# A change to a kernel

A Trainium2 kernel in Tile. Each change is traced through the code before it is run; then its result is given, and at the end why.

## The inputs

From the reference program:

~~~python
D_MODEL = 2048
BATCH = 1
SEQ = 256
DEPTH = 2
CHUNK = 64
Q_BLOCK = 128
HEAD_DIM = 128
N_HEADS = D_MODEL // HEAD_DIM
SB_HEADS = N_HEADS // 2
DIFF_HEADS = N_HEADS - SB_HEADS
SB_DIM = HEAD_DIM
DIFF_QK_DIM = HEAD_DIM // 2
DIFF_V_DIM = HEAD_DIM
ROT_DIM = DIFF_QK_DIM // 4
ROPE_THETA = 500000.0
SB_WIDTH = SB_HEADS * SB_DIM
DIFF_QK_WIDTH = DIFF_HEADS * 2 * DIFF_QK_DIM
DIFF_V_WIDTH = DIFF_HEADS * DIFF_V_DIM
MIX_WIDTH = SB_WIDTH + DIFF_V_WIDTH
IN_WIDTH = 3 * SB_WIDTH + 2 * DIFF_QK_WIDTH + DIFF_V_WIDTH
D_FF = (-(-8 * D_MODEL // 3) + 255) // 256 * 256
EPS = 1e-6
kernel_name = "stickbreak_diffattn_hybrid_encoder"
_drawn_inputs = setup_inputs
def setup_inputs(seed: int = 0) -> dict:
    key = jax.random.key(seed)
    ks = jax.random.split(key, 16)
    f32 = jnp.float32
    def nrm(k, shape, fan_in):
        return jax.random.normal(k, shape, f32) * (fan_in ** -0.5)
    def gain(k, shape):
        return 1.0 + 0.02 * jax.random.normal(k, shape, f32)
    return {
        "x": jax.random.normal(ks[0], (BATCH, SEQ, D_MODEL), f32),
        "w_in": nrm(ks[1], (DEPTH, D_MODEL, IN_WIDTH), D_MODEL),
        "w_o": nrm(ks[2], (DEPTH, MIX_WIDTH, D_MODEL), MIX_WIDTH),
        "sb_out_norm": gain(ks[3], (DEPTH, SB_HEADS, SB_DIM)),
        "diff_subln": gain(ks[4], (DEPTH, DIFF_HEADS, DIFF_V_DIM)),
        "lambda_q1": 0.1 * jax.random.normal(ks[5], (DEPTH, DIFF_QK_DIM), f32),
        "lambda_k1": 0.1 * jax.random.normal(ks[6], (DEPTH, DIFF_QK_DIM), f32),
        "lambda_q2": 0.1 * jax.random.normal(ks[7], (DEPTH, DIFF_QK_DIM), f32),
        "lambda_k2": 0.1 * jax.random.normal(ks[8], (DEPTH, DIFF_QK_DIM), f32),
        "pre_mix_norm": gain(ks[9], (DEPTH, D_MODEL)),
        "post_mix_norm": gain(ks[10], (DEPTH, D_MODEL)),
        "pre_ffn_norm": gain(ks[11], (DEPTH, D_MODEL)),
        "post_ffn_norm": gain(ks[12], (DEPTH, D_MODEL)),
        "w_gate": nrm(ks[13], (DEPTH, D_MODEL, D_FF), D_MODEL),
        "w_up": nrm(ks[14], (DEPTH, D_MODEL, D_FF), D_MODEL),
        "w_down": nrm(ks[15], (DEPTH, D_FF, D_MODEL), D_FF),
    }
def setup_inputs(seed=0):
    import zlib
    import numpy as np
    out = dict(_drawn_inputs(seed))
    spreads = {}
    factors = {'sb_out_norm': 3.381, 'diff_subln': 4.005, 'post_ffn_norm': 3.664}
    for name, (base, spread) in spreads.items():
        noise = np.random.default_rng([zlib.crc32(name.encode()), seed]).standard_normal(out[name].shape)
        drawn = base * np.exp(spread * noise) if base else spread * noise
        out[name] = __import__('jax').numpy.asarray(drawn.astype(out[name].dtype))
    for name, factor in factors.items():
        out[name] = (out[name] * factor).astype(out[name].dtype)
    return out
~~~

## The kernel

This version passes the check below. Parts that the changes do not touch are left out, as marked.

~~~python
import math
from contextlib import ExitStack, nullcontext
import concourse.bass as bass
import concourse.tile as tile
from concourse import mybir
from concourse._compat import with_exitstack
from concourse.masks import make_identity
F32 = mybir.dt.float32
F32R = mybir.dt.float32r
BF16 = mybir.dt.bfloat16
AF = mybir.ActivationFunctionType
ALU = mybir.AluOpType
AX = mybir.AxisListType
PSUM = bass.MemoryType.PSUM
P = 128
D = 2048
S = 256
L = 2
NT = S // P
KT = D // P
NH = 8
FF = 5632
CW = 512
EPS = 1e-6
NEG = -1e30
LOOKAHEAD = 4
# ... lines 27 to 32 stand in the diff
LAST_O = (3, 7)
O_SEVEN = (5, 6)
PAIRS = ((6, 8), (10, 7), (9, 0), (11, 2), (1, 3), (4, 5))
IN_SEVEN = (4, 5)
IN_ORDER = (0, 1, 4, 2, 5, 3, 6, 7)
IN_NOW = ((), IN_SEVEN, IN_SEVEN, IN_SEVEN, IN_SEVEN, ())
# ... lines 39 to 58 left out
FORESEEN_PER_LAYER = [(c, kp) for c in FORESEEN for kp in FORESEEN[c]]
# ... lines 60 to 63 left out
def weight_order():
    order = []
# ... lines 66 to 68 left out
    plan = []
    sevens, plain, own = set(), set(), set()
    for l in range(L):
# ... lines 72 to 78 left out
        order_o = [(c, kp) for kp in KP_O for c in (0, 1)]
        order_o += [(c, kp) for kp in LATE_O for c in (2, 3)] + [(c, kp) for c in (2, 3) for kp in LAST_O]
        lay["order_o"] = order_o
        for c, kp in order_o:
# ... lines 83 to 99 left out
def weights_laid_out(inputs):
    import numpy as np
    order = weight_order()[0]
    out = np.empty((len(order), P, 2 * CW), np.float32)
    for o, (name, l, kp, c) in zip(out, order):
# ... lines 105 to 132 left out
def kernel_body(
    ctx: ExitStack,
# ... lines 135 to 143 left out
    x_columns: bass.AP,
    gain_columns: bass.AP,
    weights_in_turn: bass.AP,
# ... lines 147 to 156 stand in the diff
        return ps.tile([P, CW], F32, tag="b", bufs=3, name=name)
    def last_bank(name):
        return ps.tile([P, CW], F32, tag="o", bufs=1, name=name)
    def four_banks(odd, names):
        makers = (bank, bank, bank, last_bank) if odd else (acc_bank,) * 4
        return [make(n) for make, n in zip(makers, names)]
    order, plan, sevens, plain, own = weight_order()
    stream = [weights_in_turn[i].rearrange("p (k n) -> p k n", k=2) for i in range(len(order))]
# ... lines 165 to 196 left out
        return tc.issue_after(next(load.ins for j, load in reversed(usual) if j <= i - LEAD))
    sums = {}
    foreseen, found, thirds = {}, {}, []
    def foresee(l):
        jobs = [plan[l]["up"][c, kp] for c, kp in FORESEEN_PER_LAYER]
        tiles = {}
# ... lines 203 to 210 left out
        for n, i in enumerate(jobs):
            tiles[i] = [x_pool[0].tile([P, 2, CW], F32, tag="W", bufs=2 * len(jobs), name=f"{q}{i}") for q in ("Gf", "Tf")]
# ... lines 213 to 249 left out
    def mixed_weights(i):
        g, u = raws[i - 1], raws[i]
        hi = wpool.tile([P, 2, CW], F32R, tag="hi", bufs=6, name=f"hi{i}")
        lo = wpool.tile([P, 2, CW], F32R, tag="lo", bufs=6, name=f"lo{i}")
        if i in own:
            th = wpool.tile([P, 2, CW], F32R, tag="hi", bufs=6, name=f"Th{i}")
            tl = wpool.tile([P, 2, CW], F32R, tag="lo", bufs=6, name=f"Tl{i}")
# ... lines 257 to 292 left out
            hi = wpool.tile([P, 2, CW], F32R, tag="hi", bufs=6, name=f"hi{i}")
            nc.scalar.activation(hi, raw, AF.Copy)
            lo = wpool.tile([P, 2, CW], F32R, tag="lo", bufs=6, name=f"lo{i}")
# ... lines 296 to 311 left out
    def weights(i, ahead):
        feed(i + 1 + ahead)
        return ready[i]
# ... lines 315 to 326 left out
        cols = slice(h * D // 2, (h + 1) * D // 2)
# ... lines 328 to 334 left out
    rooms = ctx.enter_context(tc.tile_pool(name="rooms", bufs=4, side="right", reuse_waits="tile"))
# ... lines 336 to 340 left out
    def new_x_pool(nm):
        if x_pool[0] is not None:
            x_pool[0].release()
        x_pool[0] = tc.alloc_tile_pool(name=nm, bufs=1, side="right", reuse_waits="tile")
        return x_pool[0]
    new_x_pool("x0")
    idle = wpool.tile([P, CW], BF16, tag="lo", bufs=6, name="idle")
# ... lines 348 to 376 left out
    def lambdas():
# ... lines 378 to 392 left out
        for l in range(L):
# ... lines 394 to 396 left out
            for q in range(2):
                col = lamsign[:, l, 2 * q + 1 : 2 * q + 2]
# ... lines 399 to 420 left out
    def transposed(t, g0, tiles, cols=range(4)):
        for cg in cols:
            pb = acc_bank(f"xT_ps{t}_{cg}")
            for j in range(4):
                k = cg * 4 + j
                nc.tensor.transpose(pb[:, j * P : (j + 1) * P], x_part(t, k * P, P), ident)
            for j in range(4):
                k = cg * 4 + j
                rounded = nc.scalar.activation(
                    tiles[k][:, 0, t * P : (t + 1) * P], pb[:, j * P : (j + 1) * P], AF.Copy, scale=gains[:, g0 + k : g0 + k + 1]
                )
            for j in range(4):
                k = cg * 4 + j
                rest = nc.vector.scalar_tensor_tensor(
                    out=tiles[k][:, 1, t * P : (t + 1) * P],
                    in0=pb[:, j * P : (j + 1) * P],
                    scalar=gains[:, g0 + k : g0 + k + 1],
                    in1=tiles[k][:, 0, t * P : (t + 1) * P].bitcast(F32),
                    op0=ALU.mult,
# ... lines 440 to 445 stand in the diff
        ss = small.tile([P, 1], F32, tag="ssx", name=f"ssx_{nm}_{t}")
        part = small.tile([P, 4], F32, tag="ssp", name=f"ssp_{nm}_{t}")
        for h in range(4):
            if parts is None:
                junk = pool.tile([P, CW], F32, tag="t2", name=f"junk_{nm}_{t}_{h}")
                nc.scalar.activation(junk, x_part(t, h * CW, CW), AF.Square, accum_out=part[:, h : h + 1])
            else:
                nc.scalar.activation(parts[h], parts[h], AF.Square, accum_out=part[:, h : h + 1])
        nc.vector.tensor_reduce(out=ss, in_=part, axis=AX.X, op=ALU.add)
# ... lines 455 to 474 left out
    def tick():
        clock[0] += 1
        for e in list(running):
            if e[0] <= clock[0]:
                try:
                    n = next(e[1])
                    e[0] = clock[0] + (PACE if n is None else n)
                except StopIteration:
                    running.remove(e)
# ... lines 484 to 501 stand in the diff
        if c % 2 == 0:
            mg[t, c // 2] = pool.tile([P, 2, CW], F32, tag="qk", bufs=4, name=f"mg_{nm}_{t}_{c}")
        m = mg[t, c // 2][:, c % 2, :]
        nc.vector.tensor_tensor(out=m, in0=acc, in1=gpost[:, c * CW : (c + 1) * CW], op=ALU.mult)
    def evac_sum(pool, acc, mg, ssm, gpost, c, t, nm, summed=False):
        m = mg[t, c // 2][:, c % 2, :]
        if summed:
            junk = pool.tile([P, CW], F32, tag="t2", name=f"jm_{nm}_{t}_{c}")
            nc.scalar.activation(junk, acc, AF.Square, accum_out=ssm[t][:, c : c + 1])
            nc.vector.tensor_tensor(out=m, in0=acc, in1=gpost[:, c * CW : (c + 1) * CW], op=ALU.mult)
            return
        nc.vector.tensor_tensor(out=m, in0=acc, in1=m, op=shared_sign(t, c % 2))
        junk = pool.tile([P, CW], F32, tag="t2", name=f"jm_{nm}_{t}_{c}")
        nc.scalar.activation(junk, m, AF.Square, accum_out=ssm[t][:, c : c + 1])
        nc.vector.tensor_tensor(out=m, in0=m, in1=gpost[:, c * CW : (c + 1) * CW], op=ALU.mult)
    def rescale(mg, ssm, t, nm, then=None, newest=None):
        halves = newest is not None
        tot = small.tile([P, 6], F32, tag="tot", name=f"tot_{nm}_{t}")
        three, most, half, ms, u, r = (tot[:, j : j + 1] for j in range(6))
        fourth = ssm[t][:, 3:4]
        nc.vector.tensor_reduce(out=three, in_=ssm[t][:, 0:3], axis=AX.X, op=ALU.add)
        nc.vector.tensor_scalar(out=most, in0=three, scalar1=1.0 / D, scalar2=EPS, op0=ALU.mult, op1=ALU.add)
        nc.vector.tensor_scalar(out=half, in0=three, scalar1=-0.5 / D, scalar2=-0.5 * EPS, op0=ALU.mult, op1=ALU.add)
        nc.scalar.activation(u, fourth, AF.Ln, scale=1.0 / D, bias=most)
        nc.scalar.activation(r, u, AF.Exp, scale=-0.5)
        nc.vector.tensor_scalar(out=ms, in0=fourth, scalar1=-0.5 / D, scalar2=half, op0=ALU.mult, op1=ALU.add)
        newton(r, u, ms)
# ... lines 529 to 535 stand in the diff
            nc.tensor.matmul(xb, turned, mg[t, 0][:, 0, :], start=False, stop=True)
        for c in range(4):
            if halves and c == 0:
                continue
            if halves and c == 3:
                for a in (0, CW // 2):
                    sl = x_part(t, c * CW + a, CW // 2)
                    nc.vector.scalar_tensor_tensor(
                        out=sl, in0=mg[t, 1][:, 1, a : a + CW // 2], scalar=r, in1=sl, op0=ALU.mult, op1=ALU.add
                    )
                    nc.sync.dma_start(ov[t][:, c * CW + a : c * CW + a + CW // 2], sl)
                continue
            sl = x_part(t, c * CW, CW)
            nc.vector.scalar_tensor_tensor(
                out=sl, in0=mg[t, c // 2][:, c % 2, :], scalar=r, in1=sl, op0=ALU.mult, op1=ALU.add
            )
            if then is not None:
                then(t, c)
        if halves:
            nc.scalar.copy(first, xb)
            nc.scalar.dma_start(ov[t][:, 0:CW], first)
    def store(t, c):
        cols = slice(c * CW, (c + 1) * CW)
        nc.sync.dma_start(ov[t][:, cols], x_part(t, c * CW, CW))
    def norm_pair(pool, ob, mix, mixed, h0, gcol, nm):
# ... lines 561 to 576 left out
        if nm[0] == "d":
            both = early_room([P, 2, 2, S], f"mix_{nm}", F32R)
        for j in range(2):
            mix[h0 + j] = both[:, j] if nm[0] == "d" else pool.tile([P, 2, S], F32R, tag="mixs", bufs=NH, name=f"mix_{nm}_{j}")
# ... lines 581 to 596 left out
    def attend(pool, kind, l, g, st, mix, mixed):
        for hp in range(2):
# ... lines 599 to 604 left out
            for j in range(2):
                cols = slice((2 * hp + j) * P, (2 * hp + j + 1) * P)
# ... lines 607 to 614 left out
            g0 = (64 if kind == "sb" else 80) + l * NH + h0
# ... lines 616 to 672 left out
    def diff_weights(pool, l, g, st, j):
        q, k = st["q"], st["k"]
        for hp in range(2):
# ... lines 676 to 737 left out
            if hp not in st["pT"]:
                st["pT"][hp] = pool.tile([P, 2 * (S + P)], F32, tag="w", bufs=3, name=f"pT_{l}_{g}_{hp}")
            w = st["pT"][hp]
# ... lines 741 to 743 left out
            st["w"][hp, j] = tuple(wj[:, b * P : (b + 1) * P] for b in range(3))
        st["scored"] += 1
    def rotate(pool, tok, t, nm):
# ... lines 747 to 750 left out
            return rope_sb[:, t, a:b].unsqueeze(1).to_broadcast([P, NH, b - a])
        eng = nc.gpsimd
        eng.tensor_tensor(out=ra, in0=v16, in1=table(0, 16), op=ALU.mult)
# ... lines 754 to 759 stand in the diff
            kp = len(xr)
            xr.append(pool.tile([P, 2, S], F32, tag="tok", name=f"xr{kp}"))
            nc.sync.dma_start(xr[kp], x_columns[:, 2 * kp : 2 * kp + 2, :])
        opened = []
        def split(k):
            g, src = gains[:, k : k + 1], xr[k // 2][:, k % 2, :]
            if k == 0:
                with tc.high_priority(offset=URGENT):
                    opened.append(nc.vector.tensor_scalar(out=xT[k][:, 0, :], in0=src, scalar1=g, scalar2=None, op0=ALU.mult))
            else:
                nc.scalar.activation(xT[k][:, 0, :], src, AF.Copy, scale=g)
            nc.vector.scalar_tensor_tensor(
                out=xT[k][:, 1, :], in0=src, scalar=g, in1=xT[k][:, 0, :].bitcast(F32), op0=ALU.mult, op1=ALU.subtract
# ... lines 773 to 777 left out
        both = []
# ... lines 779 to 781 left out
                wpool.tile([P, 2, CW], F32R, tag="hi", bufs=6, name=f"hi{i}"),
                wpool.tile([P, 2, CW], F32R, tag="lo", bufs=6, name=f"lo{i}"),
            ))
            raws.append(both[i][0])
        for kk in range(2):
# ... lines 787 to 790 left out
        for kk in range(2):
            split(kk)
            for raw, hi, lo in both:
                nc.scalar.activation(hi[:, kk, :], raw[:, kk, :], AF.Copy)
                with tc.issue_after(opened[0].ins):
                    nc.vector.tensor_tensor(out=lo[:, kk, :], in0=raw[:, kk, :], in1=hi[:, kk, :].bitcast(F32), op=ALU.subtract)
        for i in range(2):
            ready[i] = both[i][1:]
        fed[0] = 2
        for kp in range(KT // 2):
            if kp:
                split(2 * kp)
                split(2 * kp + 1)
# ... lines 804 to 811 stand in the diff
                next(stats)
            if kp >= 4 and kp - 4 < len(IN_SEVEN):
                sums_of(IN_SEVEN[kp - 4])
    def first_stats(pool, rs):
        parts = []
        for t in range(NT):
            for h in range(0, 4, 2):
                both = early_room([P, 2, CW], f"x0_{t}_{h}")
                for j in (h, h + 1):
                    parts.append(both[:, j - h, :])
                    nc.sync.dma_start(parts[-1], xv[t][:, j * CW : (j + 1) * CW])
                if t == 1 and h == 2:
                    late_constants(pool)
                    rs += [inv_rms(u, pool, "in0", parts[4 * u : 4 * u + 4]) for u in range(NT)]
                    scales(rs)
                yield
    def scales(rs):
        for t in range(NT):
# ... lines 830 to 843 stand in the diff
            st = tiles[2 * kp + kk]
            nc.vector.tensor_tensor(out=f[:, kk, :], in0=st[:, 0, :].bitcast(F32), in1=st[:, 1, :].bitcast(F32), op=ALU.add)
        return token_sums(pool, spool, bufs, f[:, 0, 0:P], f[:, 1, 0:P], f[:, 0, P:S], f[:, 1, P:S], f"{nm}_{kp}", **kw)
    def mixer_in(pool, l, rs, xT, mix, mixed):
# ... lines 848 to 850 left out
        def sums_of(kp):
            forms[kp] = pair_forms(pool, pool.sums, len(IN_SEVEN), xT, kp, f"in{l}")
        for n, cc in enumerate(PAIRS):
            banks = four_banks(n == 0, [f"in{l}_{c}_{t}" for t in range(NT) for c in cc])
            mine = IN_NOW[n]
            w, toks = None, {}
            def settle(t):
                with tc.high_priority(offset=URGENT):
                    for col, c in enumerate(cc):
# ... lines 860 to 864 left out
                        st = heads.setdefault((kind // 3, g), {"w": {}, "pT": {}, "scored": 0})
                        if kind in (2, 5):
                            if t == 0:
                                st["half"] = pool.tile([P, NT, CW], F32, tag="v", bufs=2, name=f"v{l}_{c}")
# ... lines 869 to 878 left out
            def flip(c, toks):
                kind, g = divmod(c, 2)
                st = heads[kind // 3, g]
                before = {(0, 0): (1, 0), (0, 1): (1, 1)}.get((kind // 3, g))
# ... lines 883 to 895 left out
                if "qdone" in st and "kdone" in st:
                    if kind < 3:
                        start(stick_weights(pool, l, g, st))
                        start(attend(pool, "sb", l, g, st, mix, mixed))
                    else:
                        for j in range(2):
                            start(diff_weights(pool, l, g, st, j), 1 + 3 * j)
                        start(attend(pool, "df", l, g, st, mix, mixed))
            if n == 0 and l == 0:
                opening(pool, banks, xT, first_stats(pool, rs), sums_of, settle)
                start(lambdas())
            else:
                kps = IN_ORDER if n else tuple(range(KT // 2))
                extra = None
                burst[0] = clock[0] + 4 * kps.index(mine[0]) if mine and n else None
                for j, kp in enumerate(kps):
                    first, last = j == 0, j == len(kps) - 1
                    if n == 0 and 2 <= j < 2 + len(IN_SEVEN):
                        sums_of(IN_SEVEN[j - 2])
                    if n == 0 and 3 <= j < 7:
                        put_away(f"in{l}", j - 3)
                    if kp in mine:
                        if extra is None:
                            assert math.inf not in taken
                            extra = four_banks(True, [f"{q}_in{l}_{n}" for q in ("p1", "p6", "p7", "q5")])
                        seven_in(banks, extra, forms[kp], xT, l, cc, kp, kp == mine[0], kp == mine[-1])
                        if kp == mine[-1]:
                            burst[:] = None, clock[0] + SETTLE
                            w = pool.tile([P, 4, CW], F32, tag="gpost", bufs=1, name=f"w{l}_{n}")
                            with tc.high_priority(offset=URGENT):
                                shared_part(extra, [w[:, i, :] for i in range(4)])
                            if n + 1 < len(PAIRS) and IN_NOW[n + 1]:
                                burst[0] = clock[0] + 4 * (len(kps) - 1 - j) + 4 * IN_ORDER.index(IN_NOW[n + 1][0])
                            else:
# ... lines 930 to 940 stand in the diff
                            eight_in(banks, xT, l, cc, kp, (t,), first, last)
                            if last:
                                settle(t)
                    else:
                        eight_in(banks, xT, l, cc, kp, range(NT), first, last)
                    if j == 0 and n == len(PAIRS) - 1:
                        xs[:] = [[late_room([P, D // 2], f"x{l}_{t}_{h}") for h in range(2)] for t in range(NT)]
# ... lines 948 to 951 left out
            for c in cc:
                if c // 2 not in (2, 5):
                    start(flip(c, toks), wait if c // 2 < 3 else wait + 18)
                    wait += 3
    def seven_in(banks, extra, sums, xT, l, cc, kp, first, last):
        hi, lo = weights(plan[l]["in"][cc[0], kp], LOOKAHEAD)
        m = weights(plan[l]["in"][cc[1], kp], LOOKAHEAD)
        seven_products(banks, extra, sums, *pair_blocks(xT, kp), hi, lo, m, first, last)
    def pair_blocks(tiles, kp):
        e, o = tiles[2 * kp], tiles[2 * kp + 1]
        return (e[:, 0, 0:P], e[:, 1, 0:P]), (o[:, 0, 0:P], o[:, 1, 0:P]), (o[:, 0, P:S], o[:, 1, P:S])
    def load_gain(pool, v, nm, gp=None):
        if gp is None:
            gp = pool.tile([P, D], F32, tag="gpost", bufs=1, name=f"gpost_{nm}")
# ... lines 966 to 978 stand in the diff
        nc.vector.tensor_tensor(out=s[:, 1, :], in0=s[:, 0, :], in1=a11, op=ALU.subtract)
        nc.vector.tensor_tensor(out=s[:, 2, :], in0=a11, in1=a21, op=ALU.subtract)
        nc.vector.tensor_tensor(out=s[:, 3, :], in0=a12, in1=s[:, 1, :], op=ALU.subtract)
        if spool is None:
            both = late_room([P, 2, 4, P], f"ss{nm}", F32R)
            sh, sl = both[:, 0], both[:, 1]
        else:
            sh = spool.tile([P, 4, P], F32R, tag=tags[0], bufs=bufs, name=f"sh{nm}")
            sl = spool.tile([P, 4, P], F32R, tag=tags[1], bufs=bufs, name=f"sl{nm}")
        nc.scalar.activation(sh, s, AF.Copy)
        nc.vector.tensor_tensor(out=sl, in0=s, in1=sh.bitcast(F32), op=ALU.subtract)
        return [(sh[:, j, :], sl[:, j, :]) for j in range(4)]
    def seven_products(banks, extra, sums, a11, a12, a22, hi, lo, m, first, last):
# ... lines 992 to 1013 left out
    def shared_sign(t, col):
        return ALU.subtract if (t, col) == (1, 0) else ALU.add
    xT = None
    for l in range(L):
        pool = Rooms(tc, f"att{l}")
        if l == 0:
            xT = x_tiles("xT0")
# ... lines 1021 to 1023 left out
        mix, mixed = {}, set()
        mixer_in(pool, l, rs, xT, mix, mixed)
        new_x_pool(f"ahead{l}")
        start(foresee(l), AHEAD_AT)
# ... lines 1028 to 1043 stand in the diff
        open_sums[0] = True
# ... lines 1045 to 1052 stand in the diff
            hi, lo = weights(i, LOOKAHEAD)
            m = weights(j, LOOKAHEAD)
            seven_products(got, extra, forms[kp], *pair_blocks(mix, kp), hi, lo, m, kp == O_SEVEN[0], kp == O_SEVEN[-1])
            if kp == O_SEVEN[-1]:
                for t in range(NT):
                    mg[t, 1] = pool.tile([P, 2, CW], F32, tag="qk", bufs=4, name=f"mg_o{l}_{t}_1")
                shared_part(extra, [mg[t, 1][:, h, :] for t in range(NT) for h in range(2)])
                for c in (2, 3):
                    nc.vector.tensor_tensor(out=accs[c, 1], in0=accs[c, 1], in1=mg[1, 1][:, c - 2, :], op=shared_sign(1, c - 2))
        assert all(plan[l]["up"][at] in foreseen for at in FORESEEN_PER_LAYER)
        new_x_pool(f"xF{l}")
# ... lines 1064 to 1086 stand in the diff
        pool = tc.alloc_tile_pool(name=f"ffn{l}", bufs=5, reuse_waits="tile")
        gu = tc.alloc_tile_pool(name=f"gu{l}", bufs=1, reuse_waits="tile")
        mix_pool[0] = gu
        for tag, bufs, shape in (("sh", len(SEVEN), [P, 4, P]), ("sl", len(SEVEN), [P, 4, P]), ("G", 3, [P, 2, CW]), ("T", 4, [P, 2, CW])):
            gu.tile(shape, F32, tag=tag, bufs=bufs, name=f"place_{tag}{l}")
        mix_raw[:] = gu, 3, 4, plan[l]["down"][0, 0]
        act = []
        forms = {}
        def pair_sums(kp):
            f = pool.tile([P, 2, S], F32, tag="t2", name=f"f{l}_{kp}")
            for kk in range(2):
# ... lines 1098 to 1112 stand in the diff
            e, o = xT[2 * kp], xT[2 * kp + 1]
            a11, a12, a22 = (e[:, 0, 0:P], e[:, 1, 0:P]), (o[:, 0, 0:P], o[:, 1, 0:P]), (o[:, 0, P:S], o[:, 1, P:S])
            seven_products(banks, extra, forms[kp], a11, a12, a22, hi, lo, m, first, last)
        for c in range(FF // CW):
            banks = four_banks(1 - c % 2, [f"c{q}_{l}_{c}" for q in ("11", "12", "21", "22")])
# ... lines 1118 to 1136 stand in the diff
                seven(banks, extra, c, kp, kp == mine[0], kp == mine[-1])
                if kp == mine[-1]:
                    w = [pool.tile([P, CW], F32, tag="t2", name=f"w{j}_{l}_{c}") for j in range(4)]
                    held[:] = shared_part(extra, w), 2
            if c < 4:
                at = early_room([P, 4, S], f"act{l}_{c}")
            elif c < FF // CW - 4:
                at = pool.tile([P, 4, S], F32, tag="act", bufs=FF // CW - 8, name=f"act{l}_{c}")
            else:
                at = late_room([P, 4, S], f"act{l}_{c}")
            act.append(at)
            sg = [w[0], w[2]]
            for t, u in ((0, w[1]), (1, w[3])):
                nc.vector.tensor_tensor(out=sg[t], in0=banks[2 * t], in1=sg[t], op=shared_sign(t, 0))
# ... lines 1151 to 1163 left out
        dn = tc.alloc_tile_pool(name=f"dn{l}", bufs=4, reuse_waits="tile")
        mix_raw[:] = dn, 3, 3, plan[l]["down"][3, FF // P // 2 - 1] + 1
        exp_ln_tables()
        gpost = load_gain(dn, post_ffn_norm[l], f"ffn{l}")
        mg = {}
        ssm = [small.tile([P, 4], F32, tag="ssm", name=f"ssm_d{l}_{t}") for t in range(NT)]
        nkp = FF // P // 2
        for half in range(2):
            split, forms = {}, {}
            mine = DOWN_SEVEN[half]
            def prep(kp):
                if kp in split or kp >= nkp:
                    return
                src = act[kp // 2][:, 2 * (kp % 2) : 2 * (kp % 2) + 2, :]
                jh = dn.tile([P, 2, S], F32R, tag="jh", bufs=4, name=f"jh{l}_{half}_{kp}")
                nc.scalar.activation(jh, src, AF.Copy)
                jl = dn.tile([P, 2, S], F32R, tag="jl", bufs=4, name=f"jl{l}_{half}_{kp}")
                nc.vector.tensor_tensor(out=jl, in0=src, in1=jh.bitcast(F32), op=ALU.subtract)
                split[kp] = (jh, jl)
                if kp in mine:
                    a11, a12, a21, a22 = src[:, 0, 0:P], src[:, 1, 0:P], src[:, 0, P:S], src[:, 1, P:S]
                    forms[kp] = token_sums(pool, mix_pool[0], 2, a11, a12, a21, a22, f"{l}_{half}_{kp}")
# ... lines 1186 to 1207 stand in the diff
                jh, jl = split[kp]
                a11, a12, a22 = ((jh[:, kk, cols], jl[:, kk, cols]) for kk, cols in ((0, slice(0, P)), (1, slice(0, P)), (1, slice(P, S))))
                hi, lo = weights(plan[l]["down"][cc[0], kp], LOOKAHEAD)
                m = weights(plan[l]["down"][cc[1], kp], LOOKAHEAD)
                seven_products(got, extra, forms[kp], a11, a12, a22, hi, lo, m, kp == mine[0], kp == mine[-1])
            tail = TAIL if half == 1 else 0
            open_sums[0] = half == 1 and l + 1 == L
            for kp in range(nkp - tail):
# ... lines 1216 to 1222 left out
                if kp not in mine:
                    down(kp, range(NT))
                    continue
# ... lines 1226 to 1228 left out
                if kp == mine[-1]:
                    for t in range(NT):
                        mg[t, half] = dn.tile([P, 2, CW], F32, tag="qk", bufs=4, name=f"mg_d{l}_{t}_{half}")
                    held[:] = shared_part(extra, [mg[t, half][:, j, :] for t in range(NT) for j in range(2)]), 2
                    if open_sums[0]:
                        for c in cc:
                            nc.vector.tensor_tensor(out=accs[c, 1], in0=accs[c, 1], in1=mg[1, half][:, c % 2, :], op=shared_sign(1, c % 2))
            if half == 1:
                xT = None
# ... lines 1238 to 1264 stand in the diff
            x_pool[0].release()
        dn.release()
        pool.release()
# ... lines 1268 to 1271 left out
_OUTS = [((1, 256, 2048), "float32")]
def _columns(inputs):
    import numpy as np
    x = np.asarray(inputs["x"]).reshape(S, KT, P).transpose(2, 1, 0)
# ... lines 1276 to 1283 left out
def kernel(**inputs):
# ... lines 1285 to 1303 left out
    got = tuple(r.results[0][f"out_{i}_dram"] for i in range(len(_OUTS)))
    return got[0]
~~~

## The check

Each version is built for the chip and then run in the instruction-level simulator with its race detector on. The run must end, and the outputs must be finite and agree with the reference within bounds. A version can fail by a data race, a semaphore race, a deadlock, NaN or inf, wrong values, a read of memory that it has not written, or a refusal by the build. The simulator fills memory that was never written with NaN and refuses most reads of bytes that still belong to an earlier tile. Tile gives a tile its slot at its first write; tiles of one tag take their slots in the order in which the code first writes them, while other ready work may be reordered; a deadlock over slots is found when the kernel is built.

## Change 1, to the kernel above

~~~diff
--- before.py
+++ after.py
@@ -27,6 +27,7 @@
 PACE = 2
 DEFER_ACT = 7
 URGENT = 50
+FIRST = 250
 TAIL = 3
 KP_O = (4, 5, 6, 7, 0, 1, 2, 3)
 LATE_O = (4, 5, 0, 1, 6, 2)
@@ -147,10 +148,45 @@
     out: bass.AP,
 ):
     nc = tc.nc
+    ctx.enter_context(tc.manual_schedule(engines={mybir.EngineType.PE}))
     const = ctx.enter_context(tc.tile_pool(name="const", bufs=1))
     small = ctx.enter_context(tc.tile_pool(name="small", bufs=4))
     wpool = ctx.enter_context(tc.tile_pool(name="wpool", bufs=1))
     ps = ctx.enter_context(tc.tile_pool(name="ps", bufs=1, space=PSUM))
+    open_sums = [False]
+    def mm(out, stat, moving, start, stop):
+        return nc.tensor.matmul(out, stat, moving, start=start, stop=stop, skip_group_check=open_sums[0])
+    def product(a, stat, moving, first, last):
+        sh, sl = stat
+        hi, lo = moving
+        mm(a, sl, hi, first, False)
+        mm(a, sh, hi, False, False)
+        return mm(a, sh, lo, False, last)
+    def two_products(banks, stat, ws, kk, first, last, rest_first=True):
+        sh, sl = stat
+        his, los = ([w[j][:, kk, :] for w in ws] for j in range(2))
+        jobs = [(sl, his)], [(sh, his), (sh, los)]
+        jobs = jobs[0] + jobs[1] if rest_first else jobs[1] + jobs[0]
+        for n, (st, moving) in enumerate(jobs):
+            for a, w in zip(banks, moving):
+                mm(a, st, w, first and n == 0, last and n == 2)
+    def pair_of(tiles, kp):
+        def stat(kk, t):
+            st = tiles[2 * kp + kk]
+            return st[:, 0, t * P : (t + 1) * P], st[:, 1, t * P : (t + 1) * P]
+        return stat
+    def eight(banks, ws, stat, toks, first, last):
+        for kk in range(2):
+            for t in toks:
+                tick()
+                two_products(banks[2 * t : 2 * t + 2], stat(kk, t), ws, kk, first and kk == 0, last and kk == 1)
+    def first_three(banks, ws, stats, column, before):
+        sixes = [(t, j, kk) for t in range(NT) for j in range(3) for kk in range(2)]
+        for n, (t, j, kk) in enumerate(sixes):
+            for at in before.get(n, ()):
+                column(*at)
+            tick()
+            two_products(banks[2 * t : 2 * t + 2], stats[j](kk, t), ws[j], kk, (j, kk) == (0, 0), False)
     def acc_bank(name):
         return ps.tile([P, CW], F32, tag="acc", bufs=4, name=name)
     def bank(name):
@@ -440,6 +476,11 @@
                     op1=ALU.subtract,
                 )
         return rounded, rest
+    def column_of(g0, tiles):
+        def column(t, cg):
+            with tc.high_priority(offset=FIRST):
+                transposed(t, g0, tiles, cols=(cg,))
+        return column
     def x_tiles(nm):
         return [x_pool[0].tile([P, 2, S], F32R, tag="xT", bufs=KT, name=f"{nm}_{k}") for k in range(KT)]
     def inv_rms(t, pool, nm, parts=None):
@@ -484,18 +525,10 @@
     def run_until(done):
         while not done():
             tick()
-    def unit(accs, stat, i, kp, toks, first, last, ahead=LOOKAHEAD):
-        hi, lo = weights(i, ahead)
-        for kk in range(2):
-            tick()
-            k = 2 * kp + kk
-            for t in toks:
-                st = stat[k]
-                sh, sl = st[:, 0, t * P : (t + 1) * P], st[:, 1, t * P : (t + 1) * P]
-                a = accs[t]
-                nc.tensor.matmul(a, sh, hi[:, kk, :], start=first and kk == 0, stop=False, skip_group_check=open_sums[0])
-                nc.tensor.matmul(a, sh, lo[:, kk, :], start=False, stop=False, skip_group_check=open_sums[0])
-                nc.tensor.matmul(a, sl, hi[:, kk, :], start=False, stop=last and kk == 1, skip_group_check=open_sums[0])
+    def unit(acc, stat, i, kp, t, last, kks=range(2)):
+        hi, lo = weights(i, 0)
+        for kk in kks:
+            product(acc, pair_of(stat, kp)(kk, t), (hi[:, kk, :], lo[:, kk, :]), False, last and kk == 1)
     def evac_chunk(pool, acc, mg, ssm, gpost, c, t, nm):
         junk = pool.tile([P, CW], F32, tag="t2", name=f"jm_{nm}_{t}_{c}")
         nc.scalar.activation(junk, acc, AF.Square, accum_out=ssm[t][:, c : c + 1])
@@ -529,7 +562,7 @@
         if halves:
             xb = acc_bank(f"xb_{nm}")
             first = x_part(t, 0, CW)
-            with tc.issue_after(newest[0].ins):
+            with tc.issue_after(newest.ins):
                 nc.tensor.matmul(xb, ident, first, start=True, stop=False)
             turned = pool.tile([P, P], F32, tag="t2", name=f"r_{nm}")
             nc.scalar.activation(turned, ident, AF.Copy, scale=r)
@@ -754,6 +787,23 @@
         eng.tensor_tensor(out=rb[:, :, 0:8], in0=v16[:, :, 8:16], in1=table(16, 24), op=ALU.mult)
         eng.tensor_tensor(out=rb[:, :, 8:16], in0=v16[:, :, 0:8], in1=table(24, 32), op=ALU.mult)
         eng.tensor_tensor(out=v16, in0=ra, in1=rb, op=ALU.add)
+    def first_pair(accs, xT, both):
+        tick()
+        tick()
+        stat = pair_of(xT, 0)
+        hi, lo = ([b[j][:, 0, :] for b in both] for j in (1, 2))
+        for t, col in ((0, 0), (0, 1), (1, 0), (1, 1)):
+            mm(accs[2 * t + col], stat(0, t)[0], hi[col], True, False)
+        for col in range(2):
+            mm(accs[col], stat(0, 0)[0], lo[col], False, False)
+            mm(accs[col], stat(0, 0)[1], hi[col], False, False)
+            mm(accs[2 + col], stat(0, 1)[1], hi[col], False, False)
+            mm(accs[2 + col], stat(0, 1)[0], lo[col], False, False)
+        tick()
+        tick()
+        ws = [b[1:] for b in both]
+        for t in range(NT):
+            two_products(accs[2 * t : 2 * t + 2], stat(1, t), ws, 1, False, False)
     def opening(pool, accs, xT, stats, sums_of, settle):
         xr = []
         def load():
@@ -804,8 +854,11 @@
             if kp + 2 < KT // 2:
                 load()
                 fetch(2 * kp + 6)
+            if kp == 0:
+                first_pair(accs, xT, both)
+                continue
             for part in ((0,), (1,)) if kp == KT // 2 - 1 else (range(NT),):
-                eight_in(accs, xT, 0, PAIRS[0], kp, part, kp == 0, kp == KT // 2 - 1, 0)
+                eight_in(accs, xT, 0, PAIRS[0], kp, part, False, kp == KT // 2 - 1, 0)
                 if kp == KT // 2 - 1:
                     settle(part[0])
             if 3 <= kp < 7:
@@ -830,14 +883,7 @@
             nc.vector.tensor_scalar_mul(rs[t][:, 1:2], rs[t][:, 0:1], 1.0 / math.sqrt(P))
             nc.vector.tensor_scalar_mul(rs[t][:, 2:3], rs[t][:, 0:1], 1.0 / 8.0)
     def eight_in(accs, xT, l, cc, kp, toks, first, last, ahead=LOOKAHEAD):
-        ws = [weights(plan[l]["in"][c, kp], ahead) for c in cc]
-        for kk in range(2):
-            for t in toks:
-                tick()
-                st = xT[2 * kp + kk]
-                stat = (st[:, 0, t * P : (t + 1) * P], st[:, 1, t * P : (t + 1) * P])
-                for col, (hi, lo) in enumerate(ws):
-                    product(accs[2 * t + col], stat, (hi[:, kk, :], lo[:, kk, :]), first and kk == 0, last and kk == 1)
+        eight(accs, [weights(plan[l]["in"][c, kp], ahead) for c in cc], pair_of(xT, kp), toks, first, last)
     def pair_forms(pool, spool, bufs, tiles, kp, nm, **kw):
         f = pool.tile([P, 2, S], F32, tag="t2", name=f"f{nm}_{kp}")
         for kk in range(2):
@@ -930,11 +976,15 @@
                                 pool.end_of_sums()
                                 mix_pool[0] = pool
                         continue
-                    if n == 0 and j < 2:
-                        if j == 0:
-                            for t in range(NT):
-                                for kp in kps[:2]:
-                                    eight_in(banks, xT, l, cc, kp, (t,), kp == kps[0], False)
+                    if n == 0 and j < 3:
+                        if j == 2:
+                            first_three(
+                                banks,
+                                [[weights(plan[l]["in"][c, k], LOOKAHEAD) for c in cc] for k in kps[:3]],
+                                [pair_of(xT, k) for k in kps[:3]],
+                                column_of(l * KT, xT),
+                                {3: ((0, 2),), 5: ((0, 3),), 6: ((1, 0), (1, 1)), 8: ((1, 2),), 9: ((1, 3),)},
+                            )
                         continue
                     if first or last:
                         for t in range(NT):
@@ -966,13 +1016,6 @@
         with in_turn():
             nc.sync.dma_start(gp, v.partition_broadcast(P))
         return gp
-    open_sums = [False]
-    def product(a, stat, moving, first, last):
-        sh, sl = stat
-        hi, lo = moving
-        nc.tensor.matmul(a, sh, hi, start=first, stop=False, skip_group_check=open_sums[0])
-        nc.tensor.matmul(a, sh, lo, start=False, stop=False, skip_group_check=open_sums[0])
-        nc.tensor.matmul(a, sl, hi, start=False, stop=last, skip_group_check=open_sums[0])
     def token_sums(pool, spool, bufs, a11, a12, a21, a22, nm, tags=("sh", "sl")):
         s = pool.tile([P, 4, P], F32, tag="t2", name=f"s{nm}")
         nc.vector.tensor_tensor(out=s[:, 0, :], in0=a21, in1=a22, op=ALU.add)
@@ -1028,16 +1071,18 @@
         gpost = load_gain(pool, post_mix_norm[l], f"mix{l}")
         mg = {}
         ssm = [small.tile([P, 4], F32, tag="ssm", name=f"ssm_o{l}_{t}") for t in range(NT)]
-        accs = {(c, t): acc_bank(f"o{l}_{c}_{t}") for c in (0, 1) for t in range(NT)}
+        got = [acc_bank(f"o{l}_{c}_{t}") for t in range(NT) for c in (0, 1)]
         forms = {}
-        for n, (c, kp) in enumerate(plan[l]["order_o"][:16]):
+        for n, kp in enumerate(KP_O):
             run_until(lambda: mixed >= {2 * kp, 2 * kp + 1})
-            unit({t: accs[c, t] for t in range(NT)}, mix, plan[l]["o"][c, kp], kp, range(NT), kp == KP_O[0], kp == KP_O[-1])
-            if kp == KP_O[-1]:
-                for t in range(NT):
-                    evac_chunk(pool, accs[c, t], mg, ssm, gpost, c, t, f"o{l}")
-            if n in (9, 11):
-                kp = O_SEVEN[(n - 9) // 2]
+            ws = [weights(plan[l]["o"][c, kp], LOOKAHEAD) for c in (0, 1)]
+            for toks in ((0,), (1,)) if kp == KP_O[-1] else (range(NT),):
+                eight(got, ws, pair_of(mix, kp), toks, kp == KP_O[0], kp == KP_O[-1])
+                if kp == KP_O[-1]:
+                    for c in (0, 1):
+                        evac_chunk(pool, got[2 * toks[0] + c], mg, ssm, gpost, c, toks[0], f"o{l}")
+            if n in (4, 5):
+                kp = O_SEVEN[n - 4]
                 forms[kp] = pair_forms(pool, pool, 4, mix, kp, f"o{l}", tags=("tok", "tok"))
         got = four_banks(True, [f"o{l}_{c}_{t}" for t in range(NT) for c in (2, 3)])
         accs = {(c, t): got[2 * t + c - 2] for c in (2, 3) for t in range(NT)}
@@ -1045,8 +1090,8 @@
         for kp in LATE_O:
             i, j = (plan[l]["o"][c, kp] for c in (2, 3))
             if kp not in O_SEVEN:
-                for c, i in ((2, i), (3, j)):
-                    unit({t: accs[c, t] for t in range(NT)}, mix, i, kp, range(NT), kp == LATE_O[0], False)
+                ws = [weights(i, LOOKAHEAD), weights(j, LOOKAHEAD)]
+                eight(got, ws, pair_of(mix, kp), (0,) if kp == LATE_O[-1] else range(NT), kp == LATE_O[0], False)
                 continue
             if kp == O_SEVEN[0]:
                 extra = four_banks(False, [f"{q}_o{l}" for q in ("p1", "p6", "p7", "q5")])
@@ -1064,23 +1109,33 @@
         xT = x_tiles(f"xF{l}")
         idx = plan[l]["o"][2, LAST_O[0]]
         last_o = [(c, kp) for c in (2, 3) for kp in LAST_O]
+        def last_unit(n, t, kks=range(2)):
+            c, kp = last_o[n]
+            unit(accs[c, t], mix, idx + n, kp, t, kp == LAST_O[-1], kks)
+        last_unit(0, 0)
+        eight(got, ws, pair_of(mix, LATE_O[-1]), (1,), False, False)
         with tc.manual_schedule(engines={mybir.EngineType.Activation, mybir.EngineType.DVE}):
             feed(idx + 6)
             for n, (c, kp) in enumerate(last_o):
-                unit({0: accs[c, 0]}, mix, idx + n, kp, (0,), False, kp == LAST_O[-1], 0)
+                if n:
+                    last_unit(n, 0)
                 if kp == LAST_O[-1]:
                     evac_sum(pool, accs[c, 0], mg, ssm, gpost, c, 0, f"o{l}")
             rescale(mg, ssm, 0, f"o{l}")
+            for n in range(3):
+                last_unit(n, 1)
+            last_unit(3, 1, (0,))
             for n, (c, kp) in enumerate(last_o):
                 feed(idx + 7 + n)
                 fetch(min(idx + 12 + n, idx + 12))
-                unit({1: accs[c, 1]}, mix, idx + n, kp, (1,), False, kp == LAST_O[-1], 0)
                 transposed(0, 32 + l * KT, xT, cols=(n,))
-                if (c, kp) == (2, LAST_O[-1]):
+                if n == 1:
                     evac_sum(pool, accs[2, 1], mg, ssm, gpost, 2, 1, f"o{l}", True)
+                if n == 2:
+                    last_unit(3, 1, (1,))
         with tc.high_priority(offset=URGENT):
             evac_sum(pool, accs[3, 1], mg, ssm, gpost, 3, 1, f"o{l}", True)
-            rescale(mg, ssm, 1, f"o{l}", lambda t, c: transposed(t, 32 + l * KT, xT, cols=(c,)))
+            rescale(mg, ssm, 1, f"o{l}")
         open_sums[0] = False
         rs = [inv_rms(t, pool, f"ffn{l}") for t in range(NT)]
         pool.release()
@@ -1098,15 +1153,8 @@
                 st = xT[2 * kp + kk]
                 nc.vector.tensor_tensor(out=f[:, kk, :], in0=st[:, 0, :].bitcast(F32), in1=st[:, 1, :].bitcast(F32), op=ALU.add)
             forms[kp] = token_sums(pool, gu if kp in SEVEN else None, len(SEVEN), f[:, 0, 0:P], f[:, 1, 0:P], f[:, 0, P:S], f[:, 1, P:S], f"{l}_{kp}")
-        def eight(banks, c, kp, toks, first, last):
-            g, u = weights(plan[l]["gate"][c, kp], LOOKAHEAD), weights(plan[l]["up"][c, kp], LOOKAHEAD)
-            for kk in range(2):
-                st = xT[2 * kp + kk]
-                for t in toks:
-                    tick()
-                    stat = (st[:, 0, t * P : (t + 1) * P], st[:, 1, t * P : (t + 1) * P])
-                    for col, (hi, lo) in enumerate((g, u)):
-                        product(banks[2 * t + col], stat, (hi[:, kk, :], lo[:, kk, :]), first and kk == 0, last and kk == 1)
+        def both(c, kp):
+            return [weights(plan[l][name][c, kp], LOOKAHEAD) for name in ("gate", "up")]
         def seven(banks, extra, c, kp, first, last):
             hi, lo = weights(plan[l]["gate"][c, kp], LOOKAHEAD)
             m = weights(plan[l]["up"][c, kp], LOOKAHEAD)
@@ -1118,19 +1166,23 @@
             mine = gate_sevens(c)
             order = FIRST_ORDER if c == 0 else tuple(range(KT // 2))
             if c == 0:
-                for t in range(NT):
-                    for kp in order[:2]:
-                        eight(banks, c, kp, (t,), kp == order[0], False)
-                order = order[2:]
+                first_three(
+                    banks,
+                    [both(c, kp) for kp in order[:3]],
+                    [pair_of(xT, kp) for kp in order[:3]],
+                    column_of(32 + l * KT, xT),
+                    {6: ((1, 0), (1, 1)), 8: ((1, 2),), 9: ((1, 3),)},
+                )
+                order = order[3:]
             extra = None
-            for n, kp in enumerate(order):
+            for n, kp in enumerate(order, KT // 2 - 2 - len(order) if c == 0 else 0):
                 if n == 1 and c in AWAY_AT:
                     put_away(f"ffn{l}", AWAY_AT.index(c))
                 if (c, n) in FORM_AT:
                     with after_rests():
                         pair_sums(FORM_AT[c, n])
                 if kp not in mine:
-                    eight(banks, c, kp, range(NT), kp == 0, kp == order[-1])
+                    eight(banks, both(c, kp), pair_of(xT, kp), range(NT), kp == 0, kp == order[-1])
                     continue
                 if kp == mine[0]:
                     extra = four_banks(c % 2, [f"{q}_{l}_{c}" for q in ("p1", "p6", "p7", "q5")])
@@ -1186,22 +1238,14 @@
             cc = (2 * half, 2 * half + 1)
             got = four_banks(half, [f"dn{l}_{c}_{t}" for t in range(NT) for c in cc])
             accs = {(c, t): got[2 * t + c % 2] for c in cc for t in range(NT)}
+            def halves(kp):
+                jh, jl = split[kp]
+                return lambda kk, t: (jh[:, kk, t * P : (t + 1) * P], jl[:, kk, t * P : (t + 1) * P])
             def down(kp, toks):
                 for n in range(3):
                     prep(kp + n)
-                jh, jl = split[kp]
                 ws = [weights(plan[l]["down"][c, kp], LOOKAHEAD) for c in cc]
-                for kk in range(2):
-                    tick()
-                    tick()
-                    first, last = kp == 0 and kk == 0, kp == nkp - 1 and kk == 1
-                    for t in toks:
-                        sh, sl = jh[:, kk, t * P : (t + 1) * P], jl[:, kk, t * P : (t + 1) * P]
-                        for c, (hi, lo) in zip(cc, ws):
-                            nc.tensor.matmul(accs[c, t], sh, hi[:, kk, :], start=first, stop=False, skip_group_check=open_sums[0])
-                            nc.tensor.matmul(accs[c, t], sh, lo[:, kk, :], start=False, stop=False, skip_group_check=open_sums[0])
-                        for c, (hi, lo) in zip(cc, ws):
-                            nc.tensor.matmul(accs[c, t], sl, hi[:, kk, :], start=False, stop=last, skip_group_check=open_sums[0])
+                eight(got, ws, halves(kp), toks, kp == 0, kp == nkp - 1)
             def down_seven(kp):
                 for n in range(3):
                     prep(kp + n)
@@ -1238,27 +1282,41 @@
                 if l + 1 < L:
                     new_x_pool(f"x{l + 1}")
                     xT = x_tiles(f"xI{l}")
-            for t in range(NT):
-                if not tail:
+            if not tail:
+                for t in range(NT):
                     for c in cc:
                         evac_sum(pool, accs[c, t], mg, ssm, gpost, c, t, f"d{l}")
-                    continue
+                continue
+            def column_sums(c, t, kp, kks=range(2)):
+                hi, lo = weights(plan[l]["down"][c, kp], LOOKAHEAD)
+                for kk in kks:
+                    newest = product(accs[c, t], halves(kp)(kk, t), (hi[:, kk, :], lo[:, kk, :]), False, kp == nkp - 1 and kk == 1)
+                return newest
+            column = None if xT is None else column_of((l + 1) * KT, xT)
+            for kp in range(nkp - tail, nkp):
+                tick()
+                tick()
+                prep(kp)
+                if kp < nkp - 1:
+                    ws = [weights(plan[l]["down"][c, kp], LOOKAHEAD) for c in cc]
+                    eight(got, ws, halves(kp), (0,), False, False)
+            for t in range(NT):
                 for c in cc:
-                    for kp in range(nkp - tail, nkp):
-                        tick()
-                        prep(kp)
-                        jh, jl = split[kp]
-                        hi, lo = weights(plan[l]["down"][c, kp], LOOKAHEAD)
-                        for kk in range(2):
-                            sh, sl = jh[:, kk, t * P : (t + 1) * P], jl[:, kk, t * P : (t + 1) * P]
-                            last = kp == nkp - 1 and kk == 1
-                            nc.tensor.matmul(accs[c, t], sh, hi[:, kk, :], start=False, stop=False, skip_group_check=open_sums[0])
-                            nc.tensor.matmul(accs[c, t], sh, lo[:, kk, :], start=False, stop=False, skip_group_check=open_sums[0])
-                            newest = [nc.tensor.matmul(accs[c, t], sl, hi[:, kk, :], start=False, stop=last, skip_group_check=open_sums[0])]
+                    for kp in range(nkp - 1 if t == 0 else nkp - tail, nkp):
+                        if column is None or (t, c) != (1, cc[1]) or kp == nkp - tail:
+                            newest = column_sums(c, t, kp)
+                            continue
+                        newest = column_sums(c, t, kp, (0,))
+                        if kp == nkp - 2:
+                            column(0, 0)
+                        newest = column_sums(c, t, kp, (1,))
+                        if kp == nkp - 2:
+                            column(0, 1)
                     with tc.high_priority(offset=URGENT):
                         evac_sum(pool, accs[c, t], mg, ssm, gpost, c, t, f"d{l}", open_sums[0] and t == 1)
                 with tc.high_priority(offset=URGENT):
-                    rescale(mg, ssm, t, f"d{l}", store if xT is None else lambda t, c: transposed(t, (l + 1) * KT, xT, cols=(c,)), newest if open_sums[0] and t == 1 else None)
+                    ending = open_sums[0] and t == 1
+                    rescale(mg, ssm, t, f"d{l}", store if xT is None else None, newest if ending else None)
         if l + 1 < L:
             rs = [inv_rms(t, pool, f"in{l + 1}") for t in range(NT)]
         if l + 1 == L:
~~~

### Trace

1. The diff, in order.
- `FIRST = 250`: a new priority offset.
- `tc.manual_schedule(engines={PE})` around the whole kernel. New helpers `mm`, `two_products`, `pair_of`, `first_three`; `product` and `eight` move up, rewritten. `open_sums` moves up.
- `column_of(g0, tiles)`: transposes one group of four columns through an `acc` bank into `xT`.
- `unit` now serves one bank and one token tile. `rescale` takes `newest.ins`.
- `first_pair` and `opening`: products of kp 0 in layer 0.
- `eight_in` goes through `eight`.
- `mixer_in`, n == 0: j 0 to 2 are gathered in one `first_three` call, which also transposes columns.
- Output projection: `got` of four `acc` banks, `eight`, forms made after n 4 and 5.
- `last_unit`: last products of `w_o`. `rescale` for t = 1 no longer transposes.
- FFN: `first_three` with t = 1 columns, and the loop counter starts elsewhere.
- Down: `eight`, a new tail, `rescale` no longer transposes the next layer's `xT`. Two columns are transposed inside the tail.

2. `two_products` and group flags. `jobs` becomes `[(sl, his), (sh, his), (sh, los)]`. For each bank n runs 0, 1, 2. The start flag is `first and n == 0` and the stop flag is `last and n == 2`, so each bank is started by its first matmul and stopped by its last. The Trainium skill's PSUM page says that a group's first matmul clears the written bits of the whole bank. Each accumulator is a bank of its own (`[P, CW]` F32, 2 KiB), so no group clears another. The three products are the same three as before, in another order. This closes.

3. `first_pair`. Four `mm(..., hi[col], True, False)` open banks 0 to 3 for k = 0. The loop over `col` then adds `sh*lo` and `sl*hi` to banks 0 and 2, then 1 and 3: three products per bank. `two_products` with kk 1 follows, its first flag False. `opening` continues with `eight_in(..., False, kp == KT // 2 - 1, 0)` from kp 1. Is kk = 1 written before its read in program order? `split(kk)` for both kk stands before the kp loop, as do the `activation(hi[:, kk, :]...)` writes. The `continue` skips only the later loop with the eight_in call and the `settle` test, and the tests for `3 <= kp` and `kp >= 4`. This closes.

4. Weight slots in the output tail, where ACT and DVE also run in code order. `feed(idx + 6)` fills idx to idx+5 in six slots. The previous weights' last reader is `eight(got, ws, ..., (1,), False, False)`, emitted before the block. Then `feed(idx + 7 + n)`: n = 0 needs idx+0 free, and its readers `last_unit(0, 0)` and `last_unit(0, 1)` stand before. n = 1 and n = 2 need idx+1 and idx+2, read by the `for n in range(3)` loop. n = 3 needs idx+3, whose last reader `last_unit(3, 1, (1,))` is emitted at the end of trip n = 2. No cycle arises here.

5. Shares of t = 1 in that tail. Last_o is (2,3), (2,7), (3,3), (3,7). Units 0 to 2 for t = 1 are whole, unit 3 is split into kk 0 and kk 1. `evac_sum` of bank (2,1) at n == 1 follows unit 1, whose stop flag is set by kp 7. `evac_sum` of (3,1) follows the loop. Complete.

6. FFN columns. Token tile 0 gets `transposed(0, 32 + l * KT, xT, cols=(n,))` for n 0 to 3 before the FFN. Token tile 1 gets columns 0 and 1 before n = 6 of `first_three`, column 2 before 8, column 3 before 9. Products for t = 1 start exactly at n = 6. FIRST_ORDER is left out, so whether its first three pairs lie in columns ready by their turn cannot be settled by number. The loop after it has 5 pairs and starts at 8 - 2 - 5 = 1, which keeps the old numbering for pairs after the removed one. An entry `(0, 0)` in FORM_AT would be lost, but that constant is left out. All `pair_sums` calls come after `first_three`, thus after all four t = 1 columns.

7. Down tail. Tail pairs are 19, 20, 21 (nkp = 22). For t = 0, `eight(..., (0,), ...)` does 19 and 20 and the `column_sums` loop does 21. For t = 1, each c does 19 to 21. Stop is set at kp 21, kk 1. All products are present. In layer 0, with (t, c) = (1, 3): kp 20 brings `column(0, 0)` after kk 0 and `column(0, 1)` after kk 1. kp 21 brings none. So before `mixer_in` of layer 1 only columns 0 and 1 of token tile 0 are written. Both follow `rescale` of t = 0, which updates x. `rescale(..., None, ...)` transposes nothing.

8. `newest`. `product` returns its last matmul, and `rescale` uses `newest.ins`. In the last layer `column` is None, so each trip goes through `column_sums(c, t, kp)`, which returns a matmul. Closes.

9. Layer 1 `mixer_in`, n = 0. kps is 0..7 and `mine` is empty. The six (j, kk) steps for t = 0 use pairs 0, 1, 2, that is xT[0] to xT[5], columns 0 and 1. Those were written by step 7. At n = 3 column (0,2), at 5 (0,3), at 6 (1,0) and (1,1), at 8 (1,2), at 9 (1,3). The matmuls in the call therefore have their operands.

10. Who else reads `xT` before those columns? In the same trip, above the changed lines, stands `if n == 0 and 2 <= j < 2 + len(IN_SEVEN): sums_of(IN_SEVEN[j - 2])`. IN_SEVEN is (4, 5), so at j = 2 it calls `sums_of(4)`. That runs `forms[kp] = pair_forms(...)` at once. `pair_forms` does, for kk 0 and 1, `st = tiles[2 * kp + kk]` and `tensor_tensor(out=f[:, kk, :], in0=st[:, 0, :]..., in1=st[:, 1, :]...)`: xT[8] and xT[9], both token tiles.
Group 2 covers k = 8 to 11. Its writes are `column(0, 2)` and `column(1, 2)`, emitted in `first_three`, called later in trip j = 2. Nothing earlier writes them: step 7 gave only groups 0 and 1.

11. Can the reordering save it? Dependencies follow the traced order of accesses. The add is traced first, so the later writes are ordered after the read (write after read), never before it. The xI tiles are fresh tiles of `new_x_pool("x1")` and hold no value for k = 8, 9. Token tile 1 is not written anywhere at that point. The manual order of PE changes nothing, because the reader is on VectorE. Layer 0 avoids this: `opening` calls `sums_of` from kp 4 after splits up to 9. In trip j = 3, `sums_of(5)` comes after `first_three` and is sound.

12. Weighing. The read of xT[8] and xT[9] in layer 1 before their first write is certain on every schedule. It would yield NaN if the bytes were read, but the read itself is refused as of a tile nobody wrote. An open point is whether the build reports it as a slot cycle, since the slot comes at the first write, which waits for the read. The plain description stays a read of unwritten memory. The forecast is that the version fails so.

Verdict before the run: it reads memory that it has not written, or goes out of bounds (chance of passing: 5 in 100).

### Result

The version read memory that it had not written, or went out of bounds.

~~~text
RuntimeError: Attempt to read data for sbuf tensor xI0_8_9787 (id: 1837) accessed memory that's potentially conflicting with
  - Th385_9657 (line 296, id: 1809)
~~~

## Trying a fix

Step 10 found this fault: the refused tensor, xI0_8, is tile k = 8 of layer 1's xT, the first that sums_of(4) reads, and it conflicts with Th385. Call sums_of(4) after first_three in the same trip, which leaves its place before put_away and sums_of(5) unchanged.

~~~diff
--- before.py
+++ after.py
@@ -957,5 +957,5 @@
                 for j, kp in enumerate(kps):
                     first, last = j == 0, j == len(kps) - 1
-                    if n == 0 and 2 <= j < 2 + len(IN_SEVEN):
+                    if n == 0 and 3 <= j < 2 + len(IN_SEVEN):
                         sums_of(IN_SEVEN[j - 2])
                     if n == 0 and 3 <= j < 7:
@@ -986,4 +986,5 @@
                                 {3: ((0, 2),), 5: ((0, 3),), 6: ((1, 0), (1, 1)), 8: ((1, 2),), 9: ((1, 3),)},
                             )
+                            sums_of(IN_SEVEN[0])
                         continue
                     if first or last:
~~~

Both token tiles of group 2 are now written before xT[8] and xT[9] are summed, and sums_of(5) follows in trip j = 3. The tile counts and the order of the two sums stay the same. The remaining risk is a fault hidden behind this one, such as a slot cycle or a missing first write elsewhere under the fixed PE order. The repaired read was the only definite fault in the trace, so a pass is likely. Chance of passing: 86 in 100.

The patched version passed the check.

The run confirms the one moved call. It cures the fault: the same sum is now traced after its operands' writes. No part of the change is given up, and the sum needs `column(1, 2)` in any case. `sums_of(5)` already stood after `first_three`, so no further place needs mending. The run used the check's inputs in the simulator, and the patched version was not run on a chip.

## Why change 1 failed

The rule is that a read must stand, in traced order, after the writes of the bytes that it reads, because Tile derives dependencies from that order and gives the slot at the tile's first write. It comes from the checker's stated rules and the code's order.

Before the change, `rescale` received `lambda t, c: transposed(...)`, so every column group of layer 1 was traced before `mixer_in`, and `sums_of(4)` was safe in trip j = 2.

A chip would be harmed too (not run): `forms[4]` feeds `seven_in` in passes n = 1 to 4, built from bytes that are not x.

The trace in hindsight. Steps 9 to 11 decided it, and their numbers hold when recounted: 2 * 4 = 8, and group 2 is k = 8 to 11.

Step 12 is false in "It would yield NaN if the bytes were read, but the read itself is refused as of a tile nobody wrote": the message reports a potential conflict with the bytes of another tile, Th385, and refuses the read for that. Its open doubt about a slot cycle is settled: the version failed by the read, and no slot deadlock was reported.

Step 4 rested on the left-out body of `feed`, and step 6 on the left-out `FIRST_ORDER` and `FORM_AT`. The patched version keeps those lines and passes, so neither hides a failure in the check.

To carry over. When a change moves a tile's writes to a later place in the code, list every reader of that tile between the old place and the new one, helpers on other engines included, and check that each that needs the written bytes stands after the moved write.
